# A change to a kernel

A Trainium2 kernel in raw Bass. Each change is traced through the code before it is run; then its result is given, and at the end why.

## The inputs

From the reference program:

~~~python
D_MODEL = 1024
BATCH = 1
SEQ = 1024
DEPTH = 2
CHUNK = 64
N_MEM = 256
N_HEADS = 4
HEAD_DIM = 64
BRANCH_W = N_HEADS * HEAD_DIM
N_BRANCH = 4
Q_BLOCK = 128
ROPE_BASE = 10000.0
N_EXPERTS = 16
N_GROUPS = 4
EXPERTS_PER_GROUP = N_EXPERTS // N_GROUPS
TOP_K = 2
D_EXPERT = 512
DEEPNORM_ALPHA = (2.0 * DEPTH) ** 0.25
DEEPNORM_BETA = (8.0 * DEPTH) ** -0.25
LN_EPS = 1e-5
GN_EPS = 1e-6
MASK_VALUE = -1e30
FOX_FORGET_BIAS = 2.0
COL_SIZES = (
    BRANCH_W, BRANCH_W, BRANCH_W, N_HEADS,
    BRANCH_W, BRANCH_W, BRANCH_W, BRANCH_W,
    BRANCH_W, BRANCH_W, BRANCH_W, BRANCH_W,
    BRANCH_W,
    N_BRANCH * D_MODEL,
)
SPLIT_POINTS = tuple(int(v) for v in np.cumsum(COL_SIZES)[:-1])
N_IN = int(sum(COL_SIZES))
FOX_F_COL = 3 * BRANCH_W
kernel_name = 'hybrid_fox_retnet_hgrn2_mem_moe_deepnorm'
_drawn_inputs = setup_inputs
def setup_inputs(seed: int = 0) -> dict:
    key = jax.random.key(seed)
    ks = jax.random.split(key, 16)
    nrm = jax.random.normal
    f32 = jnp.float32
    x = nrm(ks[0], (BATCH, SEQ, D_MODEL), f32)
    mem = nrm(ks[1], (BATCH, N_MEM, D_MODEL), f32)
    w_in = nrm(ks[2], (DEPTH, D_MODEL, N_IN), f32) * D_MODEL ** -0.5
    b_in = 0.02 * nrm(ks[3], (DEPTH, N_IN), f32)
    b_in = b_in.at[:, FOX_F_COL:FOX_F_COL + N_HEADS].add(FOX_FORGET_BIAS)
    w_mem_kv = nrm(ks[4], (DEPTH, D_MODEL, 2 * BRANCH_W), f32) * D_MODEL ** -0.5
    hgrn_lb = 1.0 + 0.1 * nrm(ks[5], (DEPTH, BRANCH_W), f32)
    hgrn_norm_g = 1.0 + 0.1 * nrm(ks[6], (DEPTH, HEAD_DIM), f32)
    w_branch = nrm(ks[7], (DEPTH, N_BRANCH, BRANCH_W, D_MODEL), f32) * (BRANCH_W ** -0.5) * DEEPNORM_BETA
    w_out = nrm(ks[8], (DEPTH, D_MODEL, D_MODEL), f32) * (D_MODEL ** -0.5) * DEEPNORM_BETA
    ln_g = 1.0 + 0.1 * nrm(ks[9], (DEPTH, 2, D_MODEL), f32)
    ln_b = 0.02 * nrm(ks[10], (DEPTH, 2, D_MODEL), f32)
    w_router = nrm(ks[11], (D_MODEL, N_EXPERTS), f32) * D_MODEL ** -0.5
    b_router = 0.01 * nrm(ks[12], (N_EXPERTS,), f32)
    w_e_in = nrm(ks[13], (DEPTH, N_EXPERTS, D_MODEL, 2 * D_EXPERT), f32) * D_MODEL ** -0.5
    w_e_out = nrm(ks[14], (DEPTH, N_EXPERTS, D_EXPERT, D_MODEL), f32) * (D_EXPERT ** -0.5) * DEEPNORM_BETA
    return {'x': x, 'mem': mem, 'w_in': w_in, 'b_in': b_in, 'w_mem_kv': w_mem_kv,
            'hgrn_lb': hgrn_lb, 'hgrn_norm_g': hgrn_norm_g, 'w_branch': w_branch, 'w_out': w_out,
            'ln_g': ln_g, 'ln_b': ln_b, 'w_router': w_router, 'b_router': b_router,
            'w_e_in': w_e_in, 'w_e_out': w_e_out}
def setup_inputs(seed=0):
    import zlib
    import numpy as np
    out = dict(_drawn_inputs(seed))
    spreads = {}
    factors = {'hgrn_lb': 3.127}
    for name, (base, spread) in spreads.items():
        noise = np.random.default_rng([zlib.crc32(name.encode()), seed]).standard_normal(out[name].shape)
        drawn = base * np.exp(spread * noise) if base else spread * noise
        out[name] = __import__('jax').numpy.asarray(drawn.astype(out[name].dtype))
    for name, factor in factors.items():
        out[name] = (out[name] * factor).astype(out[name].dtype)
    return out
~~~

## The kernel

This version passes the check below. Parts that the changes do not touch are left out, as marked.

~~~python
from contextlib import ExitStack
import concourse.bass as bass
from concourse import mybir
# ... lines 4 to 9 stand in the diff
P = 128
LAYERS = 2
T = 1024
D = 1024
NT = T // P
KD = D // P
H = 4
HD = 64
BW = H * HD
NBR = 4
N_MEM = 256
MT = N_MEM // P
CH = 64
E = 16
# ... lines 24 to 27 left out
HALF = 512
ALPHA = (2.0 * LAYERS) ** 0.25
LN_EPS = 1e-5
# ... lines 31 to 36 stand in the diff
C_MQ = C_HF + 4 * BW
# ... lines 38 to 41 left out
UNITS = 18
GATE_U, OUT_U = 8, 16
# ... lines 44 to 52 left out
def trunk(nc, x, mem, w_in, b_in, w_mem_kv, hgrn_lb, hgrn_norm_g, w_branch, w_out, ln_g, ln_b,
          w_router, b_router, w_e_in, w_e_out, consts, chunk_mask, out):
    with ExitStack() as ctx:
        def sb(name, shape, dt=F32):
            return ctx.enter_context(nc.sbuf_tensor(name, shape, dt))
        def pb(name):
            return ctx.enter_context(nc.psum_tensor(name, [P, 2, HALF], F32))
        per = {}
        def sem(name, per_layer=0):
# ... lines 62 to 77 stand in the diff
        CO = sb("CO", [P, N_CONST])
        hmask = sb("hmask", [P, P], I32)
        bT = sb("bT", [P, 6 + NBR * KD])
        omlb = sb("omlb", [P, BW])
        ngain = sb("ngain", [P, HD])
        wr = sb("wr", [P, KD, E])
        brt = sb("brt", [P, E])
        ON = sb("ON", [P, 2, BW])
        ZF = sb("ZF", [P, 4, NT * H])
# ... lines 87 to 91 left out
        st = sb("st", [P, 32])
# ... lines 93 to 95 left out
        tabf = sb("tabf", [P, TILES + 2])
        PA, PB, PC, PD = pb("PA"), pb("PB"), pb("PC"), pb("PD")
        def co(name):
# ... lines 99 to 112 stand in the diff
        lnp = [XT[:, 0:D], XT[:, D:2 * D], RA[:, 5 * D:6 * D], RA[:, 7 * D:8 * D]]
        zeros = RA[:, 7 * D:8 * D]
        x2 = [OT[:, (4 + i) * D:(5 + i) * D] for i in range(4)]
        xres = [XT[:, (4 + i) * D:(5 + i) * D] for i in range(2)]
# ... lines 117 to 121 left out
        def flat(psum, n=2 * HALF):
            return psum[:, :, :].rearrange("p a b -> p (a b)")[:, 0:n]
        def heads(ap, n=H):
            return ap.rearrange("p (h d) -> p h d", h=n)
        def by_bank(psum, n, c0=0):
# ... lines 127 to 135 left out
        c_ld = sem("c_ld")
        x0_ld = sem("x0_ld")
# ... lines 138 to 144 left out
        nat_ld = [sem(f"nat_ld{i}") for i in range(NT + MT)]
        bt_tr = sem("bt_tr", 1)
        nat_tr = sem("nat_tr")
        nat_a = sem("nat_a")
        nat_v = sem("nat_v")
        mt_st = sem("mt_st")
        mt_ld = sem("mt_ld", 16)
# ... lines 152 to 159 stand in the diff
        pj_v = sem("pj_v", 40)
# ... lines 161 to 205 left out
        wbr_used = sem("wbr_used", KD)
# ... lines 207 to 212 stand in the diff
        o_mm = sem("o_mm", NT)
        o_rd = sem("o_rd", NT)
        o_var = sem("o_var", NT)
# ... lines 216 to 230 left out
        wei_ld = [sem(f"wei_ld{k}") for k in range(KD)]
# ... lines 232 to 239 left out
        y_st = sem("y_st")
# ... lines 241 to 251 stand in the diff
        @block.sync
        def _(sp):
            sp.dma_start(CO[:, :], consts).then_inc(c_ld, 16)
            for t in range(NT + MT):
                if t < NT:
                    sp.dma_start(RC[:, t * D:(t + 1) * D], x[0, t * P:(t + 1) * P, :]).then_inc(nat_ld[t], 16)
# ... lines 258 to 266 stand in the diff
                    slot = u % 2
                    sp.wait_ge(w_used, at(w_used, u + 1))
                    if u == 0:
                        c0, n, src = 0, 2 * BW, w_mem_kv
                    elif u in (1, 2, 3):
                        c0, n = {1: (C_FQ, 2 * BW), 2: (C_MQ, BW), 3: (C_FV, BW + H)}[u]
                        src = w_in
                    elif u < GATE_U:
                        c0, n, src = C_RQ + (u - 4) * HALF, HALF, w_in
# ... lines 276 to 282 stand in the diff
                load_unit(1)
                for u in range(2, GATE_U):
                    load_unit(u)
                sp.wait_ge(pj_v, at(pj_v, 40))
                sp.sem_inc(passed, 1)
                with sp.Fori(0, KD // 2) as dd:
                    for b in range(2):
# ... lines 290 to 296 stand in the diff
                        sp.dma_start(WBR[b], w_branch[l, :, :, bass.ds(d * P, P)].rearrange(
                            "n (j p) c -> p (n j) c", p=P)).then_inc(wbr_ld[b], 16)
                load_unit(OUT_U)
                load_unit(OUT_U + 1)
                sp.wait_ge(g_mm, at(g_mm, 64))
                for i, src in enumerate((ln_g, ln_b)):
                    sp.dma_start(lnp[i], src[l, 0:1, :].to_broadcast([P, D])).then_inc(lnp_ld, 16)
                sp.wait_ge(x0_ld, 16)
                for i in range(4):
                    sp.wait_ge(x2_st[i], at(x2_st[i], 16))
                    sp.sem_inc(passed, 1)
# ... lines 308 to 320 left out
                with sp.Fori(0, n_tiles) as i:
                    g = g0 + i
                    e = sp.value_load(tab[0:1, bass.ds(i, 1)], min_val=0, max_val=E - 1)
                    for k in range(KD):
                        sp.wait_ge(wei_used, g * KD + (k + 1))
                        sp.dma_start(WEI[:, k, :], w_e_in[l, e, k * P:(k + 1) * P, :]).then_inc(wei_ld[k], 16)
                    sp.wait_ge(row_tr, g + l + 1)
                    sp.dma_start(ROW, rows[bass.ds(i * P + P, P), :]).then_inc(row_ld, 16)
                    for k in range(KF):
                        sp.wait_ge(weo_used, g * KF + (k + 1))
# ... lines 331 to 345 stand in the diff
            pool.dma_start(WK[0:1, 2048:2048 + 2 * BW], hgrn_lb.rearrange("l (a c) -> a (l c)", a=1)
                           ).then_inc(lb_ld, 16)
            pool.wait_ge(lb_v, 2)
# ... lines 349 to 360 stand in the diff
                for a, c0, n in ((0, C_FQ, 4), (4, C_MQ, 2), (6, C_GATE, NBR * KD)):
                    pool.dma_start(b_rows[a:a + n, :], b_in[l, c0:c0 + n * P].rearrange("(c p) -> c p", p=P)
                                   ).then_inc(par_ld, 16)
                pool.dma_start(ngain[:, :], hgrn_norm_g[bass.ds(l, 1), :].to_broadcast([P, HD])).then_inc(par_ld, 16)
                pool.dma_start(omlb[:, :], keep_rate[bass.ds(l, 1), :].to_broadcast([P, BW])).then_inc(par_ld, 16)
# ... lines 366 to 390 left out
                for t in range(NT):
# ... lines 392 to 398 left out
                    if t == 2:
                        pool.wait_ge(ln2_ld, at(ln2_ld, 32))
# ... lines 401 to 405 left out
        def _(act):
            act.preload_act_table_set("natural_log_exp_and_others")
            act.wait_ge(lb_v, 1)
# ... lines 409 to 422 stand in the diff
                        act.drain()
# ... lines 424 to 440 stand in the diff
                    t, i = units[n]
# ... lines 442 to 447 left out
                    else:
                        act.wait_ge(pt_tr, at(pt_tr, n))
                        for h in range(H):
                            q = nc.scalar.activation(s[:, h * N_MEM:(h + 1) * N_MEM],
                                                     flat(PB)[:, perm(h) * N_MEM:(perm(h) + 1) * N_MEM], ACT.Exp,
                                                     bias=nm[:, n % 2, 4 + perm(h):5 + perm(h)], scale=QK_SCALE,
                                                     accum_out=rs[:, n % 4, h:h + 1])
                        q.then_inc(p_ok, 1)
                def copy_pt(n):
# ... lines 457 to 461 left out
                    nc.scalar.copy(WK[:, (2 + n % 2) * T:(2 + n % 2) * T + w], flat(PC, w)).then_inc(pt_cp, 1)
                def copy_ot(c, branch, t):
                    act.wait_ge(ot_tr, at(ot_tr, c + 1))
# ... lines 465 to 470 stand in the diff
                        copy_pt(n - 1)
# ... lines 472 to 474 left out
                act.wait_ge(pj_v, at(pj_v, 24))
                nc.scalar.activation(RN[:, :, 3 * BW:4 * BW], RN[:, :, 3 * BW:4 * BW], ACT.Silu).then_inc(r_sil, 1)
                act.preload_act_table_set("natural_log_exp_and_others")
                for t in range(NT):
                    act.wait_ge(r_tr, at(r_tr, t + 1))
                    nc.scalar.copy(WK[:, 1792:2304], PC[:, 0, :]).then_inc(r_qk, 1)
# ... lines 481 to 494 left out
                def decays(t):
# ... lines 496 to 498 left out
                    nc.scalar.activation(hdec[:, t % 2, :, :], PB[:, 1, BW:BW + 4].rearrange("p (a b) -> p a b", a=2),
                                         ACT.Exp).then_inc(h_e, 1)
                log_forget(0)
                decays(0)
                for t in range(NT):
# ... lines 504 to 506 left out
                    nc.scalar.copy(WK[:, 2304:3072], flat(PC, 768)).then_inc(h_tc, 1)
                    if t + 1 < NT:
# ... lines 509 to 514 stand in the diff
                    nc.scalar.activation(st[:, 8:12], st[:, 4:8], ACT.Ln)
                    act.drain()
                    nc.scalar.activation(st[:, 8:12], st[:, 8:12], ACT.Exp, scale=-0.5).then_inc(h_rstd, 1)
                copy_ot(4 * NT - 1, 2, NT - 1)
# ... lines 519 to 530 stand in the diff
                        act.wait_ge(o_var, at(o_var, t + 1))
                        nc.scalar.activation(st[:, 2:3], st[:, 1:2], ACT.Ln)
                        act.drain()
                        nc.scalar.activation(st[:, 2:3], st[:, 2:3], ACT.Exp, scale=-0.5).then_inc(o_rstd, 1)
                    if t >= 1:
                        act.wait_ge(x1_tr, at(x1_tr, t))
                        nc.scalar.copy(WK[:, 2048:3072], flat(PC)).then_inc(x1_cp, 1)
                act.wait_ge(rt_v, at(rt_v, 1))
                nc.scalar.activation(WK[:, 0:NT * E], WK[:, 0:NT * E], ACT.Exp).then_inc(rt_a, 1)
# ... lines 540 to 545 left out
                with act.Fori(0, n_tiles) as i:
                    g = g0 + i
                    act.wait_ge(wei_used, g * KD + 2 * KD)
                    nc.scalar.activation(WK[:, 0:FE], PA[:, 0, :], ACT.Silu).then_inc(hid_sil, 1)
                    act.wait_ge(row_tr, g + l + 2)
                    nc.scalar.copy(ROWT, flat(PC)).then_inc(row_cp, 1)
                    act.wait_ge(y_ev, g + 2)
                    act.dma_start(rows[bass.ds(i * P, P), :], WK[:, 2048:3072]).then_inc(y_st, 16)
                    act.sem_inc(passed, 1)
                act.preload_act_table_set("natural_log_exp_and_others")
                for t in range(NT + 2):
                    if t < NT:
                        act.wait_ge(f_var, at(f_var, t + 1))
# ... lines 559 to 573 stand in the diff
            v.memset(zeros, 0.0).then_inc(zero_ok, 1)
            for s, n in ((w_used, 2), (pv_mm, 1), (pt_tr, 1), (pt_cp, 1), (o_ev, 1), (ot_cp, 1),
                         (wbr_used, 2), (g_mul, 4), (g_sig, 4), (o_rd, 2), (wei_used, KD), (weo_used, KF),
                         (y_ev, 1), (y_st, 16), (y_used, 2), (x2_st[0], 16), (x2_st[1], 16), (x2_st[2], 16), (x2_st[3], 16), (hid_ok, 1)):
                v.sem_inc(s, n)
# ... lines 579 to 585 left out
            tt(lb[:, BW:2 * BW], lb[:, BW:2 * BW], WK[0:1, 2560:2560 + BW], ALU.subtract).then_inc(lb_v, 1)
# ... lines 587 to 592 left out
            v.drain()
# ... lines 594 to 626 stand in the diff
                    v.wait_ge(cb_mm, at(cb_mm, h + 1))
                    ts(cb[:, h, :], flat(PC), -1.0 / QK_SCALE, None, ALU.mult).then_inc(cb_cp, 1)
                units = att_units()
                N = len(units)
# ... lines 631 to 647 left out
                def normalize(n):
# ... lines 649 to 655 left out
                    else:
                        nc.vector.reciprocal(rs[:, n % 4, :], rs[:, n % 4, :])
                        v.drain()
# ... lines 659 to 664 stand in the diff
                            if t == NT - 1:
                                v.wait_ge(zero_st, 16)
                            evict_proj(24 + 2 * t, RN[:, t, 0:HALF], C_RQ)
# ... lines 668 to 739 left out
                for t in range(NT):
# ... lines 741 to 751 left out
                    v.sem_inc(passed, 1)
                    nc.vector.copy_predicated(paired(AT),
                                              hmask[:, :].unsqueeze(1).unsqueeze(1).to_broadcast([P, 2, 2, P]),
# ... lines 755 to 760 stand in the diff
                    ts(st[:, 4:8], st[:, 4:8], 1.0 / HD, GN_EPS, ALU.mult, ALU.add).then_inc(h_var, 1)
                    v.wait_ge(h_rstd, at(h_rstd, t + 1))
                    tt(paired(N1), by_bank(PD, HD, 2 * P), over4(st[:, 8:12]), ALU.mult)
# ... lines 764 to 767 left out
                acc, tmp = WK[:, 2048:2560], WK[:, 2560:3072]
# ... lines 769 to 774 stand in the diff
                        tt(acc if n == 0 else tmp, sg, up, ALU.mult).then_inc(g_mul, 1)
                        v.drain()
                        if n in (1, 2):
# ... lines 778 to 803 stand in the diff
                def te(i):
                    return WK[:, i * NT * E:(i + 1) * NT * E]
# ... lines 806 to 902 left out
                with v.Fori(0, n_tiles) as i:
                    g = g0 + i
                    v.wait_ge(hid_sil, g + 1)
                    tt(WK[:, 512:1024], WK[:, 0:512], PA[:, 1, :], ALU.mult).then_inc(hid_ok, 1)
                    v.wait_ge(hid_tr, g + 1)
                    nc.vector.tensor_copy(WK[:, 1024:1536], PD[:, 0, :]).then_inc(hid_cp, 1)
                    v.wait_ge(weo_used, g * KF + 2 * KF)
# ... lines 910 to 932 stand in the diff
        @block.tensor
        def _(pe):
            mm = nc.tensor.matmul
            def transposes(dst, src, n):
# ... lines 937 to 943 stand in the diff
                    pe.wait_ge(nat_a, t - 1)
                    pe.wait_ge(nat_v, t - 1)
                src = RC[:, t * D:(t + 1) * D] if t < NT else OT[:, (t - NT) * D:(t - NT + 1) * D]
# ... lines 947 to 956 stand in the diff
                    elif j >= 18:
                        pe.wait_ge(pj_v, at(pj_v, j - 17))
# ... lines 959 to 972 stand in the diff
                nc.tensor.transpose(PD[:, 0, 0:6 + NBR * KD], b_rows, ident[0:6 + NBR * KD, 0:6 + NBR * KD]
                                    ).then_inc(bt_tr, 1)
                for u, c0, n in ((1, 0, 4), (2, 4, 2)):
                    unit_loaded(u)
# ... lines 977 to 994 stand in the diff
                for t in range(NT):
                    q = nc.tensor.transpose(flat(PC)[0:H, t * P:(t + 1) * P], ZF[:, 0, t * H:(t + 1) * H], ident)
# ... lines 997 to 1009 left out
                N = len(units)
# ... lines 1011 to 1164 left out
                pe.wait_ge(ot_cp, at(ot_cp, 4 * NT + 1))
# ... lines 1166 to 1172 stand in the diff
                            tok = slice(half * HALF, (half + 1) * HALF)
# ... lines 1174 to 1181 stand in the diff
                            z.then_inc(g_mm, 1)
                        pe.drain().then_inc(w_used, 1)
                        pe.sem_inc(wbr_used, 1)
                pe.wait_ge(mix_ok, at(mix_ok, 16))
                pe.wait_ge(g_sig, at(g_sig, 64 + 4))
# ... lines 1187 to 1189 left out
                for t in range(NT + 2):
                    if t < NT:
                        if t >= 2:
# ... lines 1193 to 1200 stand in the diff
                    if t >= 2:
                        pe.wait_ge(x1_cp, at(x1_cp, t - 1))
                        for k in range(KD):
# ... lines 1204 to 1285 left out
_INS = ['x', 'mem', 'w_in', 'b_in', 'w_mem_kv', 'hgrn_lb', 'hgrn_norm_g', 'w_branch', 'w_out', 'ln_g', 'ln_b',
        'w_router', 'b_router', 'w_e_in', 'w_e_out']
def kernel(**inputs):
    import numpy as _np
# ... lines 1290 to 1296 stand in the diff
        arrays[f"in_{name}_dram"] = a
        args.append(nc.dram_tensor(f"in_{name}_dram", a.shape, _mybir.dt.from_np(a.dtype), kind="ExternalInput").ap())
# ... lines 1299 to 1302 left out
~~~

## The check

Each version is built for the chip and then run in the instruction-level simulator with its race detector on. The run must end, and the outputs must be finite and agree with the reference within bounds. A version can fail by a data race, a semaphore race, a deadlock, NaN or inf, wrong values, a read of memory that it has not written, or a refusal by the build. The simulator fills memory that was never written with NaN and refuses most reads of bytes that still belong to an earlier tile. The race detector takes semaphore waits and drains, with what follows from them, as order. Queue order serves between TensorE's matmuls and transposes, except in the row-tile case below; on another engine it does not order a compute instruction's write after an earlier compute instruction's read, whatever the distance. It also counts as data races, when nothing orders them, two engines on one PSUM bank and 32-partition quadrant, reads included; two matmuls from different row tiles of one tiling mode into one bank and quadrant; and two Pool instructions in which different Q7 cores both read or both write the same 16 partitions, the cores being counted from each operand's start partition. A wait on an engine's compute instruction covers its earlier compute instructions. Most reads of SBUF or PSUM bytes last written under another tensor's name are refused, padding included.

## Change 1, to the kernel above

~~~diff
--- before.py
+++ after.py
@@ -4,6 +4,7 @@
 F32 = mybir.dt.float32
 I32 = mybir.dt.int32
 U32 = mybir.dt.uint32
+F16 = mybir.dt.float16
 ALU = mybir.AluOpType
 ACT = mybir.ActivationFunctionType
 AX = mybir.AxisListType
@@ -31,6 +32,10 @@
 GN_EPS = 1e-6
 QK_SCALE = HD ** -0.5
 NEG = -1e30
+SX = 2.0 ** 4
+SW = 2.0 ** 10
+UN = 1.0 / (SX * SW)
+SPARE = 2
 C_FQ, C_FK, C_FV, C_FF = 0, BW, 2 * BW, 3 * BW
 C_RQ = 3 * BW + H
 C_HF = C_RQ + 4 * BW
@@ -62,16 +67,16 @@
             s = ctx.enter_context(nc.semaphore(name))
             per[name] = per_layer
             return s
-        def dram(name, shape):
-            return nc.dram_tensor(name, shape, F32, kind="Internal").ap()
-        mem_t = dram("mem_t", [P, KD * N_MEM])
+        def dram(name, shape, dt=F32):
+            return nc.dram_tensor(name, shape, dt, kind="Internal").ap()
+        mem_t = dram("mem_t", [P, 2 * KD * N_MEM], F16)
         rows = dram("rows", [TILES * P, D])
         keep_rate = dram("keep_rate", [LAYERS, BW])
         XT = sb("XT", [P, KD * T])
         OT = sb("OT", [P, 8 * T])
         RA = sb("RA", [P, 8 * T])
         RC = sb("RC", [P, 8 * T])
-        W = [sb(f"W{i}", [P, 8, HALF]) for i in range(2)]
+        W = [sb(f"W{i}", [P, 8 + SPARE, HALF]) for i in range(2)]
         WK = sb("WK", [P, 4096])
         BR = sb("BR", [P, N_NAT])
         MKV = sb("MKV", [P, 4, BW])
@@ -99,14 +104,16 @@
             a, b = CONST[name]
             return CO[:, a:b]
         ident = co("ident")
-        XTk = XT[:, :].rearrange("p (k t) -> p k t", k=KD)
+        XS = XT[:, :].bitcast(F16).rearrange("p (s k t) -> p s k t", s=2, k=KD)
+        WS = [w[:, :, :].rearrange("p k n -> p (k n)").bitcast(F16).rearrange("p (k s n) -> p k s n", s=2, n=HALF)
+              for w in W]
         OTk = OT[:, :].rearrange("p (c t) -> p c t", c=8)
-        memT = RA[:, 0:KD * N_MEM].rearrange("p (k m) -> p k m", k=KD)
+        memS = RA[:, 0:KD * N_MEM].bitcast(F16).rearrange("p (s k m) -> p s k m", s=2, k=KD)
         qkT = RC[:, 0:6 * T].rearrange("p (c t) -> p c t", c=6)
         FV = RC[:, 6 * T:8 * T].rearrange("p (t c) -> p t c", t=NT)
         RN = RA[:, :].rearrange("p (t c) -> p t c", t=NT)
         HN = RC[:, :].rearrange("p (t c) -> p t c", t=NT)
-        MIXT = RA[:, :].rearrange("p (k t) -> p k t", k=KD)
+        MIXS = RA[:, :].bitcast(F16).rearrange("p (s k t) -> p s k t", s=2, k=KD)
         X1 = RC[:, :].rearrange("p (t c) -> p t c", t=NT)
         cb = OT[:, 2 * T:6 * T].rearrange("p (h t) -> p h t", h=H)
         WBR = [BR[:, i * T:(i + 1) * T].rearrange("p (c m) -> p c m", c=8) for i in range(2)]
@@ -152,8 +159,12 @@
         ln2_ld = sem("ln2_ld", 2 * 16)
         x1a_ok = sem("x1a_ok", 1)
         x2_tr = sem("x2_tr", NT)
+        x2_hi = sem("x2_hi", NT)
         x2_cp = sem("x2_cp", NT)
+        misc_ld = sem("misc_ld")
         w_ld = [sem(f"w_ld{i}", UNITS // 2 * 64) for i in range(2)]
+        w_hi = sem("w_hi", UNITS * 8)
+        w_lo = sem("w_lo", UNITS * 8)
         w_used = sem("w_used", UNITS)
         pj = sem("pj", 56)
         pj_a = sem("pj_a", 16)
@@ -207,6 +218,8 @@
         g_mm = sem("g_mm", 64)
         g_sig = sem("g_sig", 64)
         g_mul = sem("g_mul", 64)
+        mix_f = sem("mix_f", 16)
+        mix_hi = sem("mix_hi", 16)
         mix_ok = sem("mix_ok", 16)
         lnp_ld = sem("lnp_ld", 2 * 16)
         xr_ld = [sem(f"xr_ld{i}", 4 * 16) for i in range(2)]
@@ -241,11 +254,17 @@
         y_ld = [sem(f"y_ld{i}", 8 * 16) for i in range(2)]
         y_used = sem("y_used", NT)
         f_var = sem("f_var", NT)
-        f_rstd = sem("f_rstd", NT)
+        f_ms = sem("f_ms", NT)
         f_nrm = sem("f_nrm", NT)
         f_x2 = sem("f_x2", NT)
         x2_st = [sem(f"x2_st{i}", 2 * 16) for i in range(4)]
         passed = sem("passed")
+        def in_part(part, t):
+            if t < NT:
+                return XS[:, part, :, t * P:(t + 1) * P]
+            return memS[:, part, :, (t - NT) * P:(t - NT + 1) * P]
+        def w_width(u):
+            return {2: BW, 3: BW + H}.get(u, HALF)
         def att_units():
             return [(t, i) for t in range(NT) for i in range(ATT)]
         block = ctx.enter_context(nc.Block())
@@ -258,9 +277,9 @@
                 else:
                     sp.dma_start(OT[:, (t - NT) * D:(t - NT + 1) * D], mem[0, (t - NT) * P:(t - NT + 1) * P, :]
                                  ).then_inc(nat_ld[t], 16)
-            sp.dma_start(hmask[:, :], chunk_mask).then_inc(c_ld, 16)
-            sp.dma_start(wr[:, :, :], w_router.rearrange("(k p) e -> p k e", p=P)).then_inc(c_ld, 16)
-            sp.dma_start(brt[:, :], b_router.unsqueeze(0).to_broadcast([P, E])).then_inc(c_ld, 16)
+            sp.dma_start(hmask[:, :], chunk_mask).then_inc(misc_ld, 16)
+            sp.dma_start(wr[:, :, :], w_router.rearrange("(k p) e -> p k e", p=P)).then_inc(misc_ld, 16)
+            sp.dma_start(brt[:, :], b_router.unsqueeze(0).to_broadcast([P, E])).then_inc(misc_ld, 16)
             with sp.Fori(0, LAYERS) as l:
                 at = lambda s, n: l * per[s.name] + n
                 def load_unit(u):
@@ -276,7 +295,7 @@
                     else:
                         c0, n, src = (u - OUT_U) * HALF, HALF, w_out
                     for q in range(4):
-                        sp.dma_start(W[slot][:, 2 * q:2 * q + 2, 0:n],
+                        sp.dma_start(W[slot][:, SPARE + 2 * q:SPARE + 2 * q + 2, 0:n],
                                      src[l, 256 * q:256 * q + 256, c0:c0 + n].rearrange("(k p) n -> p k n", p=P)
                                      ).then_inc(w_ld[slot], 16)
                 load_unit(0)
@@ -290,7 +309,7 @@
                         d = dd * 2 + b
                         sp.wait_ge(w_used, at(w_used, GATE_U + 1) + d)
                         for n in range(NBR):
-                            sp.dma_start(W[b][:, :, n * P:(n + 1) * P],
+                            sp.dma_start(W[b][:, SPARE:8 + SPARE, n * P:(n + 1) * P],
                                          w_in[l, :, bass.ds(C_GATE + n * D + d * P, P)].rearrange(
                                              "(k p) c -> p k c", p=P)).then_inc(w_ld[b], 16)
                         sp.wait_ge(wbr_used, at(wbr_used, 1) + d)
@@ -331,15 +350,13 @@
                         sp.dma_start(WEO[:, k, :], w_e_out[l, e, k * P:(k + 1) * P, :]).then_inc(weo_ld[k], 16)
                 sp.wait_ge(mt_st, 16)
                 sp.wait_ge(weo_used, (g0 + n_tiles) * KF + KF)
-                sp.dma_start(RA[:, 0:KD * N_MEM], mem_t).then_inc(mt_ld, 16)
+                sp.dma_start(RA[:, 0:KD * N_MEM].bitcast(F16), mem_t).then_inc(mt_ld, 16)
                 sp.sem_inc(passed, 1)
             for i in range(4):
                 sp.wait_ge(x2_st[i], LAYERS * per[x2_st[i].name] + 16)
         def gain(pool, l, t):
             pool.wait_ge(f_nrm, l * NT + t + 1)
             r = x2[t % 4]
-            nc.gpsimd.tensor_tensor(r, r, lnp[2], ALU.mult)
-            pool.drain()
             nc.gpsimd.tensor_tensor(r, r, lnp[3], ALU.add).then_inc(f_x2, 1)
         @block.gpsimd
         def _(pool):
@@ -349,12 +366,6 @@
             pool.dma_start(keep_rate.rearrange("l (a c) -> a (l c)", a=1), WK[0:1, 3072:3072 + 2 * BW]
                            ).then_inc(lb_st, 16)
             pool.wait_ge(lb_st, 16)
-            for t in (NT, NT + 1):
-                pool.wait_ge(nat_ld[t], 16)
-            pool.dma_start(out[0], x[0]).then_inc(x0_ld, 16)
-            pool.wait_ge(nat_a, NT + MT)
-            pool.wait_ge(nat_v, NT + MT)
-            pool.dma_start(mem_t, RA[:, 0:KD * N_MEM]).then_inc(mt_st, 16)
             with pool.Fori(0, LAYERS) as l:
                 at = lambda s, n: l * per[s.name] + n
                 pool.dma_start(BR[:, :], b_in[bass.ds(l, 1), C_FV:C_MQ].to_broadcast([P, N_NAT])).then_inc(par_ld, 16)
@@ -409,14 +420,34 @@
             nc.scalar.activation(WK[0:1, 3072:3072 + 2 * BW], WK[0:1, 2048:2048 + 2 * BW], ACT.Exp).then_inc(lb_a, 1)
             for t in range(NT + MT):
                 act.wait_ge(nat_tr, t + 1)
-                dst = XTk[:, 0:4, t * P:(t + 1) * P] if t < NT else memT[:, 0:4, (t - NT) * P:(t - NT + 1) * P]
-                nc.scalar.copy(dst, [PA, PB][t % 2][:, 0, :].rearrange("p (k q) -> p k q", k=4)).then_inc(nat_a, 1)
+                nc.scalar.activation(in_part(0, t), flat([PA, PB][t % 2]).rearrange("p (k q) -> p k q", k=8),
+                                     ACT.Copy, scale=SX).then_inc(nat_a, 1)
+            act.wait_ge(nat_v, NT + MT)
+            act.dma_start(mem_t, RA[:, 0:KD * N_MEM].bitcast(F16)).then_inc(mt_st, 16)
+            act.dma_start(out[0], x[0]).then_inc(x0_ld, 16)
             act.wait_ge(zero_ok, 1)
             act.dma_start(rows.rearrange("(n p) d -> p n d", p=P),
                           zeros.unsqueeze(1).to_broadcast([P, TILES, D])).then_inc(zero_st, 16)
             with act.Fori(0, LAYERS) as l:
                 at = lambda s, n: l * per[s.name] + n
+                def high_parts(u, chunks=range(8), d=None, b=None):
+                    slot = u % 2 if b is None else b
+                    c0, w0 = (8 * u, 64 * (u // 2 + 1)) if d is None else (8 * u + d * 8, 64 * (u // 2 + 1) + d * 32)
+                    n = w_width(u)
+                    for k in chunks:
+                        if k == 0:
+                            act.wait_ge(w_ld[slot], at(w_ld[slot], w0))
+                        if k >= SPARE:
+                            act.wait_ge(w_lo, at(w_lo, c0 + k - SPARE + 1))
+                        nc.scalar.activation(WS[slot][:, k, 0, 0:n], W[slot][:, k + SPARE, 0:n], ACT.Copy, scale=SW
+                                             ).then_inc(w_hi, 1)
+                high_parts(0)
+                high_parts(1)
                 for j in range(16):
+                    if j == 8:
+                        high_parts(2)
+                    if j == 14:
+                        high_parts(3)
                     if j == 4:
                         act.wait_ge(bt_tr, at(bt_tr, 1))
                         nc.scalar.copy(bT[:, :], PD[:, 0, 0:6 + NBR * KD])
@@ -424,17 +455,19 @@
                     act.wait_ge(pj, at(pj, j + 1))
                     src = PA[:, j % 2, :]
                     if j < 4:
-                        nc.scalar.copy(MKV[:, j, :], src[:, 0:BW]).then_inc(pj_a, 1)
+                        nc.scalar.activation(MKV[:, j, :], src[:, 0:BW], ACT.Copy, scale=UN).then_inc(pj_a, 1)
                     else:
                         c, half = (j - 4) // 2, j % 2
                         nc.scalar.activation(qkT[:, c, half * HALF:(half + 1) * HALF], src, ACT.Identity,
-                                             bias=bT[:, c:c + 1]).then_inc(pj_a, 1)
+                                             bias=bT[:, c:c + 1], scale=UN).then_inc(pj_a, 1)
+                high_parts(4)
                 act.wait_ge(pj_v, at(pj_v, NT))
                 nc.scalar.activation(ZF[:, 1, :], ZF[:, 0, :], ACT.Abs)
                 act.drain()
                 nc.scalar.activation(ZF[:, 2, :], ZF[:, 1, :], ACT.Exp, scale=-1.0)
                 act.drain()
                 nc.scalar.activation(ZF[:, 3, :], ZF[:, 2, :], ACT.Ln, bias=1.0).then_inc(z_a, 1)
+                high_parts(5)
                 units = att_units()
                 N = len(units)
                 def softmax_exp(n):
@@ -465,6 +498,9 @@
                     nc.scalar.copy(OTk[:, 2 * branch:2 * branch + 2, t * P:(t + 1) * P],
                                    PD[:, 1, 0:BW].rearrange("p (j q) -> p j q", j=2)).then_inc(ot_cp, 1)
                 for n in range(N + 3):
+                    if N - 4 <= n < N:
+                        i = n - (N - 4)
+                        high_parts(6 + i // 2, range(4 * (i % 2), 4 * (i % 2) + 4))
                     if n < N:
                         softmax_exp(n)
                     if 1 <= n <= N:
@@ -509,6 +545,8 @@
                         decays(t + 1)
                     if t >= 1:
                         copy_ot(3 * NT + t - 1, 2, t - 1)
+                    if t >= 4:
+                        high_parts(GATE_U, range(2 * (t - 4), 2 * (t - 4) + 2))
                     act.wait_ge(h_o, at(h_o, t + 1))
                     nc.scalar.activation(paired(WK[:, 3840:4096]), by_bank(PD, HD, 2 * P), ACT.Square).then_inc(h_sq, 1)
                     act.wait_ge(h_var, at(h_var, t + 1))
@@ -519,12 +557,21 @@
                 with act.Fori(0, KD // 2) as dd:
                     for q in range(16):
                         b, n = q // 8, q % 4
+                        if q % 8 == 2:
+                            high_parts(GATE_U + 1 + b, d=2 * dd, b=1 - b)
                         act.wait_ge(g_mm, at(g_mm, q + 1) + dd * 16)
                         act.wait_ge(g_mul, at(g_mul, q + 1) + dd * 16)
                         act.sem_inc(passed, 1)
                         bank = [PA, PB][(q % 4) // 2][:, q % 2, :]
                         nc.scalar.activation(WK[:, (q % 4) * HALF:(q % 4 + 1) * HALF], bank, ACT.Sigmoid,
-                                             bias=bT[:, bass.ds(dd * 2 + (6 + n * KD + b), 1)]).then_inc(g_sig, 1)
+                                             bias=bT[:, bass.ds(dd * 2 + (6 + n * KD + b), 1)], scale=UN
+                                             ).then_inc(g_sig, 1)
+                        if n == 3:
+                            act.wait_ge(mix_f, at(mix_f, q // 4 + 1) + dd * 4)
+                            act.sem_inc(passed, 1)
+                            nc.scalar.activation(MIXS[:, 0, bass.ds(dd * 2 + b, 1), q // 4 % 2 * HALF:(q // 4 % 2 + 1) * HALF],
+                                                 WK[:, 3072:3584].unsqueeze(1), ACT.Copy, scale=SX).then_inc(mix_hi, 1)
+                high_parts(OUT_U + 1)
                 act.preload_act_table_set("natural_log_exp_and_others")
                 for t in range(NT + 1):
                     if t < NT:
@@ -559,15 +606,17 @@
                         b = 4 * (t % 2)
                         nc.scalar.activation(st[:, b + 2:b + 3], st[:, b + 1:b + 2], ACT.Ln)
                         act.drain()
-                        nc.scalar.activation(st[:, b + 2:b + 3], st[:, b + 2:b + 3], ACT.Exp, scale=-0.5
-                                             ).then_inc(f_rstd, 1)
+                        nc.scalar.activation(st[:, b + 2:b + 3], st[:, b + 2:b + 3], ACT.Exp, scale=-0.5)
+                        act.drain()
+                        nc.scalar.activation(x2[t % 4], x2[t % 4], ACT.Copy, scale=st[:, b + 2:b + 3]
+                                             ).then_inc(f_nrm, 1)
                     if t >= 2:
                         act.wait_ge(f_x2, at(f_x2, t - 1))
                         act.dma_start(out[0, (t - 2) * P:(t - 1) * P, :], x2[(t - 2) % 4]
                                       ).then_inc(x2_st[(t - 2) % 4], 16)
                         act.wait_ge(x2_tr, at(x2_tr, t - 1))
-                        nc.scalar.copy(XTk[:, :, (t - 2) * P:(t - 1) * P],
-                                       flat([PA, PB][t % 2]).rearrange("p (k q) -> p k q", k=8)).then_inc(x2_cp, 1)
+                        nc.scalar.activation(in_part(0, t - 2), flat([PA, PB][t % 2]).rearrange("p (k q) -> p k q", k=8),
+                                             ACT.Copy, scale=SX).then_inc(x2_hi, 1)
         @block.vector
         def _(v):
             tt, ts, stt = nc.vector.tensor_tensor, nc.vector.tensor_scalar, nc.vector.scalar_tensor_tensor
@@ -594,33 +643,51 @@
             ts(ex[:, BW:2 * BW], ex[:, BW:2 * BW], -1.0, 1.0, ALU.mult, ALU.add)
             v.memset(ex[:, 0:BW], 1.0)
             v.drain().then_inc(lb_v, 1)
-            v.wait_ge(c_ld, 64)
+            v.wait_ge(c_ld, 16)
+            def low_part(dst, src, scale, high):
+                return stt(dst, src, scale, high, ALU.mult, ALU.subtract)
             for t in range(NT + MT):
-                v.wait_ge(nat_tr, t + 1)
-                dst = XTk[:, 4:8, t * P:(t + 1) * P] if t < NT else memT[:, 4:8, (t - NT) * P:(t - NT + 1) * P]
-                nc.vector.tensor_copy(dst, [PA, PB][t % 2][:, 1, :].rearrange("p (k q) -> p k q", k=4)
-                                      ).then_inc(nat_v, 1)
+                v.wait_ge(nat_a, t + 1)
+                low_part(in_part(1, t), flat([PA, PB][t % 2]).rearrange("p (k q) -> p k q", k=8), SX, in_part(0, t)
+                         ).then_inc(nat_v, 1)
+            v.wait_ge(misc_ld, 48)
             with v.Fori(0, LAYERS) as l:
                 at = lambda s, n: l * per[s.name] + n
+                def low_parts(u, chunks=range(8), d=None, b=None):
+                    slot = u % 2 if b is None else b
+                    c0 = 8 * u if d is None else 8 * u + d * 8
+                    n = w_width(u)
+                    for k in chunks:
+                        v.wait_ge(w_hi, at(w_hi, c0 + k + 1))
+                        low_part(WS[slot][:, k, 1, 0:n], W[slot][:, k + SPARE, 0:n], SW, WS[slot][:, k, 0, 0:n]
+                                 ).then_inc(w_lo, 1)
                 v.memset(rstate[:, :, :], 0.0)
                 v.memset(hstate[:, 0, 0, :, :], 0.0)
                 v.wait_ge(par_ld, at(par_ld, 96))
+                for u in range(4):
+                    low_parts(u)
                 for t in range(NT):
                     v.wait_ge(pj, at(pj, 17 + t))
                     src = PA[:, t % 2, :]
-                    tt(FV[:, t, :], src[:, 0:BW], BR[:, 0:BW], ALU.add)
-                    tt(ZF[:, 0, t * H:(t + 1) * H], src[:, BW:BW + H], BR[:, BW:BW + H], ALU.add).then_inc(pj_v, 1)
+                    stt(FV[:, t, :], src[:, 0:BW], UN, BR[:, 0:BW], ALU.mult, ALU.add)
+                    stt(ZF[:, 0, t * H:(t + 1) * H], src[:, BW:BW + H], UN, BR[:, BW:BW + H], ALU.mult, ALU.add
+                        ).then_inc(pj_v, 1)
+                    if t % 2 == 1:
+                        low_parts(4, range(t - 1, t + 1))
                 v.wait_ge(z_a, at(z_a, 1))
                 stt(ZF[:, 0, :], ZF[:, 0, :], 0.0, ZF[:, 3, :], ALU.min, ALU.subtract).then_inc(z_v, 1)
                 def evict_proj(j, dst, c0):
                     v.wait_ge(pj, at(pj, j + 1))
-                    tt(dst, PA[:, j % 2, :], BR[:, c0 - C_FV:c0 - C_FV + HALF], ALU.add).then_inc(pj_v, 1)
+                    stt(dst, PA[:, j % 2, :], UN, BR[:, c0 - C_FV:c0 - C_FV + HALF], ALU.mult, ALU.add
+                        ).then_inc(pj_v, 1)
                 lf_row, c_sum = WK[0:H, 2 * T:3 * T], WK[0:H, 3 * T:4 * T]
                 v.wait_ge(lf_tr, at(lf_tr, 1))
                 nc.vector.tensor_copy(lf_row, flat(PC)[0:H, :])
                 v.drain()
                 nc.vector.tensor_tensor_scan(c_sum, co("ones")[0:H, 0:1].to_broadcast([H, T]), lf_row, 0.0,
                                              ALU.mult, ALU.add).then_inc(c_row, 1)
+                low_parts(5)
+                v.wait_ge(mt_st, 16)
                 evict_proj(24, RN[:, 0, 0:HALF], C_RQ)
                 evict_proj(25, RN[:, 0, HALF:2 * HALF], C_RQ + HALF)
                 for h in range(H):
@@ -659,6 +726,9 @@
                         tt(heads(ON[:, 1, :]), heads(PD[:, 0, 0:BW]), over(rs[:, n % 4, :], HD), ALU.mult
                            ).then_inc(o_ev, 1)
                 for n in range(N + 2):
+                    if N - 4 <= n < N:
+                        i = n - (N - 4)
+                        low_parts(6 + i // 2, range(4 * (i % 2), 4 * (i % 2) + 4))
                     if n < N:
                         if units[n][1] == 0 and units[n][0] > 0:
                             t = units[n][0]
@@ -755,6 +825,8 @@
                                               by_bank(PA, P, P)).then_inc(h_am, 1)
                     if t + 1 < NT:
                         decayed(t + 1)
+                    if t >= 4:
+                        low_parts(GATE_U, range(2 * (t - 4), 2 * (t - 4) + 2))
                     v.wait_ge(h_sq, at(h_sq, t + 1))
                     nc.vector.tensor_reduce(st[:, 4:8], heads(WK[:, 3840:4096]), AX.X, ALU.add)
                     v.drain()
@@ -769,6 +841,8 @@
                 with v.Fori(0, KD // 2) as dd:
                     for q in range(16):
                         b, half, n = q // 8, q // 4 % 2, q % 4
+                        if q % 8 == 2:
+                            low_parts(GATE_U + 1 + b, d=2 * dd, b=1 - b)
                         v.wait_ge(g_sig, at(g_sig, q + 5) + dd * 16)
                         sg = WK[:, (q % 4) * HALF:(q % 4 + 1) * HALF]
                         up = [PC, PD][(q % 4) // 2][:, q % 2, :]
@@ -778,26 +852,33 @@
                             tt(acc, acc, tmp, ALU.add)
                             v.drain()
                         if n == 3:
-                            tt(MIXT[:, bass.ds(dd * 2 + b, 1), half * HALF:(half + 1) * HALF],
-                               acc.unsqueeze(1), tmp.unsqueeze(1), ALU.add).then_inc(mix_ok, 1)
+                            mix = WK[:, 3072:3584]
+                            tt(mix, acc, tmp, ALU.add).then_inc(mix_f, 1)
+                            v.wait_ge(mix_hi, at(mix_hi, q // 4 + 1) + dd * 4)
+                            v.sem_inc(passed, 1)
+                            hi, lo = (MIXS[:, i, bass.ds(dd * 2 + b, 1), half * HALF:(half + 1) * HALF] for i in range(2))
+                            low_part(lo, mix.unsqueeze(1), SX, hi).then_inc(mix_ok, 1)
                             v.drain()
-                def norm_stats(r, done, b=0):
+                low_parts(OUT_U + 1)
+                def norm_stats(r, done, b=0, scale=1.0):
                     for i in range(2):
                         nc.vector.bn_stats(st[:, 8 + 6 * i:14 + 6 * i], r[:, i * HALF:(i + 1) * HALF])
                     v.drain()
                     nc.vector.bn_aggr(st[:, b:b + 2], st[:, 8:20])
                     v.drain()
-                    ts(st[:, b + 1:b + 2], st[:, b + 1:b + 2], LN_EPS, None, ALU.add).then_inc(done, 1)
+                    ts(st[:, b + 1:b + 2], st[:, b + 1:b + 2], scale * scale, LN_EPS, ALU.mult, ALU.add).then_inc(done, 1)
                 for t in range(NT):
                     v.wait_ge(o_mm, at(o_mm, t + 1))
                     v.wait_ge(xr_ld[t % 2], at(xr_ld[t % 2], 16 * (t // 2 + 1)))
                     if t >= 2:
                         v.wait_ge(o_x1, at(o_x1, t - 1))
                     r = WK[:, (t % 2) * D:(t % 2 + 1) * D]
-                    stt(r, xres[t % 2], ALPHA, flat([PA, PB][t % 2]), ALU.mult, ALU.add).then_inc(o_rd, 1)
-                    v.drain()
-                    norm_stats(r, o_var)
+                    stt(r, xres[t % 2], ALPHA / UN, flat([PA, PB][t % 2]), ALU.mult, ALU.add).then_inc(o_rd, 1)
+                    v.drain()
+                    norm_stats(r, o_var, 0, UN)
                     v.wait_ge(o_rstd, at(o_rstd, t + 1))
+                    ts(st[:, 2:3], st[:, 2:3], UN, None, ALU.mult)
+                    v.drain()
                     ts(r, r, st[:, 0:1], st[:, 2:3], ALU.subtract, ALU.mult).then_inc(o_nrm, 1)
                 v.wait_ge(lg_mm, at(lg_mm, NT))
                 v.wait_ge(o_x1, at(o_x1, NT))
@@ -910,23 +991,28 @@
                     v.wait_ge(y_st, (g + 1) * 16)
                     nc.vector.tensor_copy(WK[:, 2048:3072], flat(PB)).then_inc(y_ev, 1)
                 v.wait_ge(x1a_ok, at(x1a_ok, 1))
-                for t in range(NT + 1):
+                for t in range(NT + 3):
                     if t < NT:
                         v.wait_ge(y_ld[t % 2], at(y_ld[t % 2], 32 * (t // 2 + 1)))
                         if t >= 4:
                             v.wait_ge(x2_st[t % 4], at(x2_st[t % 4], 32))
                             v.wait_ge(x2_tr, at(x2_tr, t - 3))
                         y1, y2 = (OT[:, (2 * (t % 2) + j) * D:(2 * (t % 2) + j + 1) * D] for j in range(2))
-                        r = x2[t % 4]
+                        r, b = x2[t % 4], 4 * (t % 2)
                         stt(r, y1, m12[:, 2, t:t + 1], X1[:, t, :], ALU.mult, ALU.add)
                         v.drain()
                         stt(r, y2, m12[:, 3, t:t + 1], r, ALU.mult, ALU.add).then_inc(y_used, 1)
                         v.drain()
-                        norm_stats(r, f_var, 4 * (t % 2))
-                    if t >= 1:
-                        v.wait_ge(f_rstd, at(f_rstd, t))
-                        r, b = x2[(t - 1) % 4], 4 * ((t - 1) % 2)
-                        ts(r, r, st[:, b:b + 1], st[:, b + 2:b + 3], ALU.subtract, ALU.mult).then_inc(f_nrm, 1)
+                        if t >= 2:
+                            v.wait_ge(f_nrm, at(f_nrm, t - 1))
+                        if t == 0:
+                            v.wait_ge(ln2_ld, at(ln2_ld, 32))
+                        norm_stats(r, f_ms, b)
+                        stt(r, r, st[:, b:b + 1], lnp[2], ALU.subtract, ALU.mult).then_inc(f_var, 1)
+                    if t >= 3:
+                        v.wait_ge(x2_hi, at(x2_hi, t - 2))
+                        low_part(in_part(1, t - 3), flat([PA, PB][(t - 3) % 2]).rearrange("p (k q) -> p k q", k=8), SX,
+                                 in_part(0, t - 3)).then_inc(x2_cp, 1)
                 for i in range(4):
                     v.wait_ge(x2_st[i], at(x2_st[i], 48))
                     v.sem_inc(passed, 1)
@@ -937,7 +1023,7 @@
                 for k in range(n):
                     q = nc.tensor.transpose(flat(dst)[:, k * P:(k + 1) * P], src[:, k * P:(k + 1) * P], ident)
                 return q
-            pe.wait_ge(c_ld, 64)
+            pe.wait_ge(c_ld, 16)
             for t in range(NT + MT):
                 pe.wait_ge(nat_ld[t], 16)
                 if t >= 2:
@@ -947,10 +1033,15 @@
                 transposes([PA, PB][t % 2], src, 8).then_inc(nat_tr, 1)
             pe.wait_ge(nat_a, NT + MT)
             pe.wait_ge(nat_v, NT + MT)
+            pe.wait_ge(misc_ld, 48)
             with pe.Fori(0, LAYERS) as l:
                 at = lambda s, n: l * per[s.name] + n
+                def product(dst, lhs, rhs, first, last):
+                    mm(dst, lhs(0), rhs(0), start=first, stop=False)
+                    mm(dst, lhs(0), rhs(1), start=False, stop=False)
+                    return mm(dst, lhs(1), rhs(0), start=False, stop=last)
                 def unit_loaded(u):
-                    pe.wait_ge(w_ld[u % 2], at(w_ld[u % 2], 64 * (u // 2 + 1)))
+                    pe.wait_ge(w_lo, at(w_lo, 8 * (u + 1)))
                 def bank_free(j):
                     if 2 <= j < 18:
                         pe.wait_ge(pj_a, at(pj_a, j - 1))
@@ -959,14 +1050,15 @@
                 def project(j, n, lhs, rhs):
                     bank_free(j)
                     for k in range(KD):
-                        q = mm(PA[:, j % 2, 0:n], lhs(k), rhs(k), start=k == 0, stop=k == KD - 1)
+                        q = product(PA[:, j % 2, 0:n], lambda i: lhs(k, i), lambda i: rhs(k, i), k == 0, k == KD - 1)
                     q.then_inc(pj, 1)
                     return q
                 unit_loaded(0)
                 for j in range(2):
-                    project(j, BW, lambda k: W[0][:, k, j * P:(j + 1) * P], lambda k: memT[:, k, :])
+                    project(j, BW, lambda k, i: WS[0][:, k, i, j * P:(j + 1) * P], lambda k, i: memS[:, i, k, :])
                 for j in range(2):
-                    project(2 + j, BW, lambda k: memT[:, k, j * P:(j + 1) * P], lambda k: W[0][:, k, BW:2 * BW])
+                    project(2 + j, BW, lambda k, i: memS[:, i, k, j * P:(j + 1) * P],
+                            lambda k, i: WS[0][:, k, i, BW:2 * BW])
                 pe.drain().then_inc(w_used, 1)
                 pe.wait_ge(par_ld, at(par_ld, 96))
                 pe.sem_inc(passed, 1)
@@ -977,18 +1069,19 @@
                     for c in range(n):
                         for half in range(2):
                             project(4 + (c0 + c) * 2 + half, HALF,
-                                    lambda k: W[u % 2][:, k, c * P:(c + 1) * P],
-                                    lambda k: XTk[:, k, half * HALF:(half + 1) * HALF])
+                                    lambda k, i: WS[u % 2][:, k, i, c * P:(c + 1) * P],
+                                    lambda k, i: XS[:, i, k, half * HALF:(half + 1) * HALF])
                     pe.drain().then_inc(w_used, 1)
                 unit_loaded(3)
                 for t in range(NT):
-                    project(16 + t, BW + H, lambda k: XTk[:, k, t * P:(t + 1) * P], lambda k: W[1][:, k, 0:BW + H])
+                    project(16 + t, BW + H, lambda k, i: XS[:, i, k, t * P:(t + 1) * P],
+                            lambda k, i: WS[1][:, k, i, 0:BW + H])
                 pe.drain().then_inc(w_used, 1)
                 def project_pair(first, t, which, j):
                     u = first + which
                     if t == 0:
                         unit_loaded(u)
-                    project(j, HALF, lambda k: XTk[:, k, t * P:(t + 1) * P], lambda k: W[u % 2][:, k, :])
+                    project(j, HALF, lambda k, i: XS[:, i, k, t * P:(t + 1) * P], lambda k, i: WS[u % 2][:, k, i, :])
                     if t == NT - 1:
                         pe.drain().then_inc(w_used, 1)
                 pe.wait_ge(z_v, at(z_v, 1))
@@ -1166,7 +1259,7 @@
                 pe.sem_inc(passed, 1)
                 with pe.Fori(0, KD // 2) as dd:
                     for b in range(2):
-                        pe.wait_ge(w_ld[b], at(w_ld[b], 64 * (GATE_U // 2 + 1)) + dd * 64)
+                        pe.wait_ge(w_lo, at(w_lo, 8 * (GATE_U + 1 + b)) + dd * 16)
                         pe.wait_ge(wbr_ld[b], at(wbr_ld[b], 16) + dd * 16)
                         for q in range(8 * b, 8 * b + 8):
                             half, n = q // 4 % 2, q % 4
@@ -1174,8 +1267,9 @@
                             pe.wait_ge(g_sig, at(g_sig, q + 1) + dd * 16)
                             pe.wait_ge(g_mul, at(g_mul, q + 1) + dd * 16)
                             for k in range(KD):
-                                z = mm([PA, PB][(q % 4) // 2][:, q % 2, :], W[b][:, k, n * P:(n + 1) * P],
-                                       XTk[:, k, tok], start=k == 0, stop=k == KD - 1)
+                                z = product([PA, PB][(q % 4) // 2][:, q % 2, :],
+                                            lambda i: WS[b][:, k, i, n * P:(n + 1) * P],
+                                            lambda i: XS[:, i, k, tok], k == 0, k == KD - 1)
                             for j in range(2):
                                 z = mm([PC, PD][(q % 4) // 2][:, q % 2, :], WBR[b][:, 2 * n + j, :],
                                        OTk[:, 2 * n + j, tok], start=j == 0, stop=j == 1)
@@ -1193,8 +1287,8 @@
                             pe.wait_ge(o_rd, at(o_rd, t + 1))
                         for half in range(2):
                             for k in range(KD):
-                                q = mm([PA, PB][t % 2][:, half, :], MIXT[:, k, t * P:(t + 1) * P], W[half][:, k, :],
-                                       start=k == 0, stop=k == KD - 1)
+                                q = product([PA, PB][t % 2][:, half, :], lambda i: MIXS[:, i, k, t * P:(t + 1) * P],
+                                            lambda i: WS[half][:, k, i, :], k == 0, k == KD - 1)
                         q.then_inc(o_mm, 1)
                         if t == NT - 1:
                             pe.drain().then_inc(w_used, 2)
@@ -1290,7 +1384,7 @@
     import concourse.bacc as _bacc
     from concourse import mybir as _mybir
     from concourse.bass_utils import run_bass_kernel_spmd as _run
-    nc = _bacc.Bacc("TRN2", target_bir_lowering=False, num_devices=1)
+    nc = _bacc.Bacc("TRN2", target_bir_lowering=False, num_devices=1, dynamic_dma_scratch_size=8192)
     arrays, args = {}, []
     tables, mask = constants()
     for name, a in [(n, _np.ascontiguousarray(inputs[n])) for n in _INS] + [("tables", tables), ("chunk_mask", mask)]:
~~~

### Trace

1. Hunks in order.
 - Constants: F16, SX=16, SW=1024, UN=2^-14, SPARE=2.
 - `mem_t` becomes fp16 [P,4096]. Each `W` grows to 10 chunks of 512 fp32. Views XS, WS, memS and MIXS are added over XT, W and RA.
 - Semaphores: x2_hi, misc_ld, w_hi, w_lo, mix_f, mix_hi and f_ms come; f_rstd goes.
 - Sync: misc_ld takes three loads; weights land in chunks 2..9.
 - Pool: the multiply in `gain` goes, and the mem_t and out copies move to Scalar.
 - Scalar: `high_parts`, scaled evictions, the mix high part, the LN2 scaling.
 - Vector: `low_parts`, `low_part`, UN scaling, LN statistics, a loop to NT+3.
 - Tensor: three fp16 matmuls per product, with waits on w_lo.
 - Scratch is set to 8192.

2. Space. W grows by 2·2·512·4 = 8192 bytes per partition. The Trainium skill's SBUF page gives 16 KiB of descriptor scratch; 8192 leaves 8192 free. Net growth is 0, and no other tensor is added. The remaining printed Pool DMAs are row broadcasts and small rows, and the two large copies have left that queue. Hidden Pool gathers cannot be counted.

3. Does the in-place split overwrite its own source? WS chunk k is the same 2048 bytes as fp32 chunk k. High k reads chunk k+2 and writes the first 1024 bytes of chunk k; low k writes the second 1024.
 - k=0,1 write the spare chunks. Their last readers are Tensor matmuls of unit u-2. Sync waits `w_used` before loading, and Scalar waits w_ld at k=0.
 - k=2 overwrites the source of k=0. `act.wait_ge(w_lo, at(w_lo, c0 + k - SPARE + 1))` needs low 0 done, and low 0 waited on high 0, so both reads are covered.
 - Low 2 waits w_hi of chunk 2, which followed low 0, so Vector's own write after read is also ordered.
 - k=7 reads chunk 9, the last. Widths 256 and 260 for units 2 and 3 match the loads, so no unwritten bytes are read.

4. Counts. 18·8 = 144 per layer for w_hi and w_lo. Gate call with b=0, dd=0: u=9, slot 1, w_ld 64·5 = 320, c0 72. With b=1: u=10, slot 0, w_ld 384. At dd=3, b=1 it is unit 16 with w_ld 384+192 = 576, which is OUT_U, 512 wide. Unit 17 follows the loop. Tensor waits 8·(9+b)+16dd, which is unit 8+b+2dd. Consistent.

5. Can the opening deadlock? Unit 2's high part runs at j=8; its load needs unit 0 used (j 0..3), already evicted. Unit 3 at j=14 needs unit 1 used (j 4..11), also behind. Unit 4 comes after j=15; its chunks 2.. need Vector's low parts, issued after t=1,3,5,7. Those need pj 17..24, produced from unit 3, whose low parts precede that loop. Scalar does not wait on pj_v until high_parts(4) ends. Unit 5 needs unit 3 used, done by t=7. Vector's low_parts(5) follows the scan and precedes evict 24. No cycle.

6. Attention tail. ATT is left out; four one-head units of 1024 keys and one memory unit suggest 5, hence N=40 and t=7 starting at n=35. Vector evicts t=7's projections at n=35, so unit 4 is finished before n=36 asks for unit 6. High 2 at n=36 needs Vector's low 0 at its own n=36, issued before its row statistics; Scalar has by then done softmax 35 and copy 34. At n=37 chunks 4..7 go likewise. With a smaller ATT this could stall, but the printed shapes point to 5.

7. HGRN. Unit 8 goes two chunks at a time at t=4..7. Its load waits pj_v 40. The last projection evictions are in left-out lines; they appear to belong to the retention phase. High precedes the h_o wait, low precedes the h_sq wait, and each high needs only the previous t's low.

8. Gate loop. At q=2 Scalar splits unit 9+2dd, whose load needs unit 7+2dd used; g_mm of q=0,1 of this dd proves that. At q=10, dd=3, unit 16 needs d=6 drained, and g_mm 8 and 9 are past it. At n=3 Scalar sends g_sig before waiting mix_f, so Vector can supply it; Vector then waits mix_hi. The mix buffer's reuse follows mix_hi and a drain. WK[3072:3584] is outside the sigmoid and acc/tmp ranges.

9. Input stage. Both banks of PA or PB are read by Scalar and then by Vector, which waits nat_a; Tensor reuses them only after both t-1 waits. No bank conflict. The mem_t store waits nat_v 10, which implies all of nat_a. Vector waits mt_st before `evict_proj(24` overwrites RA. Removed Pool waits on nat_a and nat_v might have guarded `b_rows`, whose place is left out; nothing printed ties it to that data. Printed c_ld waits are all 16 now.

10. Arithmetic. High×high, high×low and low×high give 2^14 times the product with about 2^-22 relative loss. x·16 is near 80 at most and w·1024 near 160, far inside fp16. Each eviction applies UN, before the bias. In the output norm r is 2^14 times too large; variance is multiplied by UN² before eps, and rstd by UN after it. In LN2, (r-mean)·g, then rstd, then the bias is the same formula. PSUM has one Vector input per instruction, and the fp16 outputs go to SBUF, so the narrow-write rule on the PSUM page does not bite. Start is set only on the first matmul of a group.

11. LN2 order. Vector t=2 waits f_nrm 1 before rewriting st[0:2], so Scalar's Ln of t=0 is done. Mean is read after a drain. Vector t=3 low part 0 waits x2_hi 1, from Scalar iteration 2, which needs f_var 3 and Pool's f_x2 1; all earlier. Vector t=4 waits x2_tr 1 and the slot-0 store. Vector t=10 takes part 7, from Scalar iteration 9, the last. Scalar reads a bank pair, then Vector, then x2_cp frees it. lnp[2] now has Vector's ln2_ld wait at t=0; its issuer is hidden, but Pool's first two y loads need nothing from Vector because y_used starts at 2.

12. Weighing. No printed line fails. The riskiest new access is high k overwriting fp32 chunk k, closed by the w_lo wait at k-SPARE+1. Residual doubt lies in hidden waits (c_ld, the w_ld of OUT units), the `b_rows` location, ATT and the halved scratch. The forecast is a pass.

Verdict before the run: it passes the check (chance of passing: 76 in 100).

### Result

The version passed the check.

## Why change 1 passed

A near version failed with a data race:

~~~text
RaceCondition: Single-core race (core 0)
WRITE(RA) without proper synchronization with prior op READ(RA) that updates mt_st to 16, but this WRITE only waited on mt_st >= 0. The prior op is SDMA packets on HWDGE queue of Activation (qActDynamicHW) engines 0,1,2,3,4,5,6,7,8,9,10,11,12,13,14,15 (#0 on engine 0).
Prior Instruction I-961 : ACT DMACopy wait:S[nat_v]>=10 out=[dt.float16@mem_t_set:[[4096, 128], [1, 4096]]] in=[dt.float16@RA_set:[[16384, 128], [1, 4096]]] queue=qActDynamicHW mode=Copy oob_is_err=True cce_op=AluOpType.bypass single_packet=False ant_dge_precooked=True  update:S[mt_st]+=16
[cut]
~~~

From that version to this one:

~~~diff
--- before.py
+++ after.py
@@ -688,4 +688,5 @@
                                              ALU.mult, ALU.add).then_inc(c_row, 1)
                 low_parts(5)
+                v.wait_ge(mt_st, 16)
                 evict_proj(24, RN[:, 0, 0:HALF], C_RQ)
                 evict_proj(25, RN[:, 0, HALF:2 * HALF], C_RQ + HALF)
~~~

The easiest place to break is the memory image in `RA`. Scalar now stores it with `act.dma_start(mem_t, RA[:, 0:KD * N_MEM].bitcast(F16))`, which raises `mt_st` by 16 on completion. That source is 4096 fp16, or 2048 fp32 columns. `RN` is a view of the same `RA`, and `evict_proj(24, RN[:, 0, 0:HALF], C_RQ)` writes columns 0 to 511.

`v.wait_ge(mt_st, 16)` stands before it and covers every later Vector write to `RN`. `nat_v` at 10 only starts the store. Memory products read `RA` too, so their completion does not show that the DMA has read it.

The near version lacks only this wait. Its message names the store I-961, its read of `RA`, and a write that waited on `mt_st >= 0`. It does not name the writer; likely it is the eviction of projection 24. The deciding rule, from the DMA page, is that only the full increment of 16 shows the transfer finished; the checker's message asks for the same order.

In the earlier passing kernel Pool issued this store. The printed lines do not show a Vector wait on `mt_st` before the `RN` writes there.

On a chip. No chip run of this version is shown, and a pass in the simulator leaves that open.

The trace in hindsight. The forecast was right. Step 9 decided it: it ties the store in `mem_t` to "Vector waits mt_st before `evict_proj(24` overwrites RA", the very line the near version lacks. Step 12 ranked the in-place weight split as riskiest; its `w_lo` wait does close that overlap, but the demonstrated race lay at step 9. Step 6 took ATT as 5 by guess, step 7 placed the last projection evictions in left-out lines, and step 11 stated who loads `y` though that is left out. Step 2 could not count hidden Pool transfers. The pass settles, for the simulator only, the doubts about hidden waits, `b_rows`, ATT and the 8192 scratch.

To carry over. When a DMA that reads a buffer moves to another queue or is reissued there, find the first later write to any view of that buffer and check that its engine waits for the DMA's full completion count, itself or by what follows from other waits, not for the event that starts it.
